# A change to a kernel

A Trainium2 kernel in raw Bass. Each change is traced through the code before it is run; then its result is given, and at the end why.

## The inputs

From the reference program:

~~~python
D_MODEL = 1024
BATCH = 1
SEQ = 256
DEPTH = 2
GRID_W = 64
CTX_LEN = 256
EPS = 1e-6
N_MOD = 6
MLA_HEADS = 4
Q_LORA = 256
KV_LORA = 128
QK_NOPE = 64
QK_ROPE = 32
V_HEAD = 64
MLA_WIDTH = MLA_HEADS * V_HEAD
MLA_SCALE = (QK_NOPE + QK_ROPE) ** -0.5
ROPE_THETA = 10000.0
Q_BLOCK = 128
SC_WIDTH = 256
SC_KERNEL = 3
SSD_HEADS = 8
SSD_HEAD_DIM = 64
SSD_WIDTH = SSD_HEADS * SSD_HEAD_DIM
SSD_GROUPS = 2
SSD_STATE = 64
SSD_CONV = 3
SSD_CHUNK = 128
SSD_GN = SSD_GROUPS * SSD_STATE
SSD_XBC = SSD_WIDTH + 2 * SSD_GN
D_MIX = MLA_WIDTH + SC_WIDTH + SSD_WIDTH
IN_MLA = Q_LORA + KV_LORA + QK_ROPE
IN_SC = 3 * SC_WIDTH
IN_SSD = SSD_WIDTH + SSD_XBC + 2 * SSD_HEADS
D_IN = IN_MLA + IN_SC + IN_SSD
D_FF = 4 * D_MODEL
HEAD_DIM = 64
PLE_DIM = 256
BLOCK = 128
N_MIXERS = 3
LN_EPS = 1e-5
DEEPNORM_ALPHA = (2 * DEPTH) ** 0.25
DEEPNORM_BETA = (8 * DEPTH) ** -0.25
A_GROUPS = ((128, 1), (512, 4), (2048, 16))
A_HEADS = D_MODEL // HEAD_DIM
A_WIDTH = A_HEADS * HEAD_DIM
def setup_inputs(seed=0):
    out = dict(first_inputs(seed))
    for name, value in second_inputs(seed + 1).items():
        if name != "x":
            out[name + "_2"] = value
    return out
def setup_inputs(seed=0):
    import zlib
    import numpy as np
    out = dict(_drawn_inputs(seed))
    spreads = {}
    factors = {'ctx': 4.209,
     'mla_q_norm': 8.0,
     'w_uq': 3.072,
     'mla_kv_norm': 8.0,
     'ssd_conv_b': 8.0,
     'ssd_d': 30.777,
     'b_sinks_2': 8.0,
     'ssd_a_log': 7.032,
     'ssd_dt_bias': 2.987,
     'ssd_norm': 3.229}
    for name, (base, spread) in spreads.items():
        noise = np.random.default_rng([zlib.crc32(name.encode()), seed]).standard_normal(out[name].shape)
        drawn = base * np.exp(spread * noise) if base else spread * noise
        out[name] = jnp.asarray(drawn.astype(out[name].dtype))
    for name, factor in factors.items():
        out[name] = (out[name] * factor).astype(out[name].dtype)
    return out
~~~

## The kernel

This version passes the check below. Parts that the changes do not touch are left out, as marked.

~~~python
import math
import numpy as np
import concourse.bass as bass
from concourse import mybir
F32 = mybir.dt.float32
F32R = mybir.dt.float32r
ALU = mybir.AluOpType
ACT = mybir.ActivationFunctionType
AX = mybir.AxisListType
P = 128
D = 1024
KC = D // P
SEQ = 256
# ... lines 14 to 34 left out
RAW_SLOTS, HALF_SLOTS = 3, 4
# ... lines 36 to 98 left out
    def tick(self, *keys):
        self.n += 1
        Signal.newest[0] = self
        for k in keys:
            self.mine[k] = self.n
        return self.sem, 1
    def at(self, key):
        return self.counts[key] if self.counts is not None else 1
# ... lines 107 to 109 left out
    def wait_ge(self, signal, value):
        if value > self.reached.get(signal.name, 0):
            self.reached[signal.name] = value
            self.engine.wait_ge(signal.sem, value)
class Unit:
    def __init__(self, kind, loads, n, key, id, blocks, x, t=None):
        self.kind, self.loads, self.n, self.key, self.id = kind, loads, n, key, id
# ... lines 117 to 120 left out
        self.sid = None
        self.by_k = key in [(0, 'kv'), (1, 'kv'), (0, 0, 0), (1, 0, 0)]
        self.alone = False
        self.bank = None
        self.halves = None
def build(nc, A, out, counts):
# ... lines 127 to 139 left out
    s_cos2 = signal("cos2")
# ... lines 141 to 227 left out
    s_rope2 = signal("rope2")
    s_rs = signal("rs")
    s_s2 = signal("s2")
    s_sc = signal("sc")
    s_sg = signal("sg")
    s_sh2 = signal("sh2")
    s_sin2 = signal("sin2")
# ... lines 235 to 275 left out
    def at(name, shape, offset, dt=F32):
        return nc.alloc_sbuf_tensor_at(name, shape, dt, offset=offset).ap()
# ... lines 278 to 300 left out
    rope = place("rope_sb", [P, 2, SEQ])
# ... lines 302 to 376 left out
    SH, RR, YA, AP_, AZ, AQ, AK, AV = [SH0, SH1], [RR0, RR1], [YA0, YA1], [AP0, AP1], [AZ0, AZ1], [AQ0, AQ1], [AK0, AK1], [AV0, AV1]
    banks = [nc.alloc_psum_tensor(f"bank{i}", [P, 512], F32).ap() for i in range(4)]
    wide = nc.alloc_psum_tensor("bank45", [P, 1024], F32).ap()
    banks += [wide[:, 0:512], wide[:, 512:1024]]
    wide_odd = nc.alloc_psum_tensor("bank67", [P, 1024], F32).ap()
# ... lines 382 to 392 left out
    units, steps = [], []
    def fm(w, rows, col, n, blocks, kind, key, x, t, between=None, more=()):
        cols = [(col, n), *more]
        n = sum(m for _, m in cols)
        loads, at_ = [], 0
        for c, m in cols:
            loads.append((0, 8 * n, at_, m, w[rows:rows + D, c:c + m].rearrange("(k p) n -> p k n", p=P)))
            at_ += m
        u = Unit(kind, loads, n, key, len(units), blocks, x, t)
        units.append(u)
        unit_steps(u, between)
    opened = []
# ... lines 405 to 427 left out
    two = [(0, P), (P, P)]
# ... lines 429 to 437 left out
    def lone_mod(l, m, bank=None):
        u = without_step(mod_units, l, m, m + 1)
        u.alone, u.bank = True, bank
        return u
    def w_in_units(l, opening):
# ... lines 443 to 446 left out
        fm(w, 0, COL_XBC + 512, 256, two, "win", (l, "bc"), x, [ALL] * 2)
        fm(w, 0, COL_XBC, 256, two, "win", (l, "xs0"), x, [ALL] * 2)
        steps.append(("mla_square", l))
        fm(w, 0, COL_XBC + 256, 256, two, "win", (l, "xs1"), x, [ALL] * 2)
        steps.append(("mla_norm", l))
        fm(w, 0, COL_GC, 256, two, "win", (l, "gc"), x, [t1] * 2)
        fm(w, 0, COL_VAL, 256, two, "win", (l, "val"), x, [t1] * 2)
# ... lines 454 to 456 left out
        fm(w, 0, COL_GB, 256, two, "win", (l, "gb"), x, [t1] * 2)
        fm(w, 0, COL_Z, 256, two, "win", (l, "z0"), x, [t1] * 2)
        steps.append(("ssd_cs", l))
        steps.append(("short_conv", l))
        fm(w, 0, COL_Z + 256, 256, two, "win", (l, "z1"), x, [t1] * 2)
# ... lines 462 to 480 left out
    steps.append(("split_hi", 1))
    steps.append(("mod_mm", m[2]))
    steps.append(("norm", 0, "mix", (0, 1), 1))
    steps.append(("split_to", 3))
# ... lines 485 to 508 left out
    for u in (u_kv, u_q):
        u.first_half_done = None
        u.halves = (3, 4)
        steps.append(("unit", u))
    fill = [(0, i) for i in range(8, 24)] + [(1, i) for i in range(0, 24)]
    def gap_units(first, second):
        u0 = without_step(*first)
# ... lines 516 to 519 left out
        u0.halves, u1.halves = (3, 4), (3, 4)
# ... lines 521 to 549 left out
    for l in range(LAYERS):
# ... lines 551 to 580 left out
        for i in range(4):
            fm(A["w_out"][l], 0, 256 * i, 256, two, "wout", (l, i), ("y", l), [t1] * 2)
            filler(40 if i == 0 else 0, (l, 20))
        steps.append(("mod_flush",))
        def ff1_unit(g, i):
            fm(A["w_ff1"][l], 0, g * D + 256 * i, 256, two, "ff1", (l, g, i), ("h", l, "ffn"), [t1] * 2)
# ... lines 587 to 593 left out
        steps.append(("mod_fuse", l, "g2"))
        for g in range(4):
            for i in range(2 if g == 0 else 0, 4):
                ff1_unit(g, i)
            for i in range(4):
                fm(A["w_ff2"][l], g * D, 256 * i, 256, two, "ff2", (l, g, i), ("f", l, g), [t1] * 2)
                filler(1, (l + 1, 8))
        steps.append(("mod_flush",))
        u0, u1, made = gap_units((kv_unit, 1), (q_unit, 1)) if l == 0 else (None, None, [])
        gap_post(l, "ffn", made)
    seq2 = [(0, SEQ)] * 2
    steps.append(("split2", 0))
    aw = A["a_w_in_2"][0]
# ... lines 607 to 631 stand in the diff
            for hq in range(4):
                us = [(3 * g * D + off + 256 * hq, "a" + what, g) for g in range(3) for what, off in (("q", 0), ("k", D))]
# ... lines 634 to 653 stand in the diff
        proj_unit(i, 1)
        steps.append(("ln", i))
        for j in range(4):
            fm(A["ple_w_gate_2"][i], 0, 256 * j, 256, two, "gate", (i, j), ("g2", i), seq2)
    steps.append(("out",))
    slot_due = [0] * RAW_SLOTS
    for u in units:
        slot_due[u.id % RAW_SLOTS] += 16 * len(u.loads)
        u.raw_due = slot_due[u.id % RAW_SLOTS]
    split_units = [u for u in units if u.kind != "mod"]
    for n, u in enumerate(split_units):
        u.sid = n
    for u in units:
        u.halves_next = 2 * sum(v.id <= u.id + 1 for v in split_units) - 1
        u.halves_ahead = u.halves_next + sum(v.id == u.id + 2 for v in split_units)
        if u.halves is not None:
            u.halves_next, u.halves_ahead = (2 * u.sid + n for n in u.halves)
    N_HALF = 2 * len(split_units)
    mods = [u.key for u in units if u.kind == "mod"]
    mod_no = {key: n for n, key in enumerate(mods)}
    last_win = {u.key[0]: u.id for u in units if u.kind == "win"}
    mla_last = {l: (l, MLA_HEADS - 1, 1) for l in range(LAYERS)}
    mod_step = {st[1].key: n for n, st in enumerate(steps) if st[0] in ("unit", "mod_mm") and st[1].kind == "mod"}
    def half_size(u):
        return 2 * u.n if u.kind == "proj" else 4 * u.n
    def segs(t):
        return [(s, slice(SEQ * s, SEQ * s + SEQ)) for s in (0, 1) if t[0] <= SEQ * s < t[1]]
# ... lines 681 to 686 left out
    def bc(ap, shape):
        return ap.broadcast_to(shape)
# ... lines 689 to 692 left out
    def parts(kind, l, which=None):
# ... lines 694 to 703 left out
    def both(b):
        return b.rearrange("p (b t) -> p b t", b=2)
    def x_parts(u):
        kind = u.x[0]
        if kind in ("h", "y", "f"):
# ... lines 709 to 712 left out
    def att_p(ip, e):
        i, p = ip
        if ip == (0, PAIRS - 1):
# ... lines 716 to 727 left out
    def _(engine):
        sp = Waits(engine)
        def load(dst, src, s):
            nc.sync.dma_start(dst, src).then_inc(s, 16)
        load(ident, A["k_ident"], vec_in)
        for name, (r, m) in VEC2.items():
            src = {"c": A["c"][0], "c_ctx": A["c_ctx"]}.get(name)
# ... lines 735 to 740 left out
        def rope_tables():
            load(rope, A["k_rope"], rope_in)
            load(axial, A["k_axial"], rope_in)
        def constant_tables():
            for name, dst in (("tri", tri), ("tri_neg", tri_neg), ("last", last)):
                load(dst, A["k_" + name], consts_in)
            load(sel[0:48], A["k_sel"], consts_in)
            for l in range(LAYERS):
                nc.sync.dma_start(dt_bias[:, l, :], A["ssd_dt_bias"][l].rearrange("a b -> (a b)").partition_broadcast(P)).then_inc(consts_in, 16)
                nc.sync.dma_start(a_log[:, l, :], A["ssd_a_log"][l].rearrange("a b -> (a b)").partition_broadcast(P)).then_inc(consts_in, 16)
                for odd in (0, 1):
                    with nc.allow_non_contiguous_dma(reason="eight values per layer"):
                        nc.sync.dma_start(d_skip[64 * odd:64 * odd + 64, l, :],
                                            A["ssd_d"][l].rearrange("(j two) -> two j", two=2)[odd].partition_broadcast(64)).then_inc(consts_in, 16)
# ... lines 755 to 758 left out
        for u in units:
            if u.key == (0, "bc"):
# ... lines 761 to 764 left out
            if u.id >= RAW_SLOTS:
                before = units[u.id - RAW_SLOTS]
                if before.kind == "mod":
                    sp.wait_ge(s_gemm, s_gemm.at(("blk", before.id, 0)))
                else:
                    sp.wait_ge(s_lo_ready, s_lo_ready.at(2 * before.sid + 1))
            for off, width, c, m, src in u.loads:
                dst = raw[u.id % RAW_SLOTS][:, off:off + width].rearrange("p (k n) -> p k n", n=u.n)
                with nc.allow_non_contiguous_dma(reason="sixteen columns of step sizes"):
                    load(dst[:, :, c:c + m], src, raw_in[u.id % RAW_SLOTS])
            if u.kind == "win" and u.key == (1, "kv"):
# ... lines 776 to 788 left out
    def _(engine):
# ... lines 790 to 801 left out
        def block_readers(u, bi):
            if u.key[1:] == ("kv",) and bi == 1:
# ... lines 804 to 806 left out
            if u.kind in ("aq", "ak"):
                return ((s_cos2, u.key + (u.kind,)),)
            if u.kind == "bkv":
                return ((s_cos2, u.key + ("kb",)),) if bi == 0 else ((s_vb2, bi - 1),)
            if u.kind == "gate" or u.kind == "ff1" and u.packed:
                return ((s_sg if u.kind == "gate" else s_relu, u.key),)
            signal = {"wout": s_y_copy, "ff1": s_relu, "ff2": s_f_add, "av": s_v2, "az": s_z2, "gate": s_sg, "out2": s_v32}[u.kind]
# ... lines 814 to 833 left out
        def unit(u, halves=(0, 1), only=None):
# ... lines 835 to 853 left out
            if u.kind == "proj":
                (xh, xl), t_at = x_parts(u)
                for half in halves:
                    s = (2 * u.sid + half) % HALF_SLOTS
                    pe.wait_ge(s_lo_ready, s_lo_ready.at(2 * u.sid + half))
# ... lines 859 to 864 left out
                    ins.then_inc(*s_gemm.tick(("blk", u.id, half), ("half", 2 * u.sid + half)))
# ... lines 866 to 868 left out
            for half in halves:
                s = (2 * u.sid + half) % HALF_SLOTS
                pe.wait_ge(s_lo_ready, s_lo_ready.at(2 * u.sid + half))
# ... lines 872 to 876 left out
                for bi, kk in turns:
# ... lines 878 to 880 left out
                    if half == 0 and kk == 0:
                        if u.packed and bi == 0:
                            both = next_bank((u.id, 0), *block_readers(u, 0), *block_readers(u, 1))
# ... lines 884 to 897 left out
                    first, final = k == 0 and not (u.packed and bi == 1), k == KC - 1
# ... lines 899 to 944 left out
        def mla_norm(l):
# ... lines 946 to 949 left out
            nc.tensor.matmul(b[:, 0:T], ones, RSM[:, 0, :], start=True, stop=True).then_inc(*s_mla_sum.tick(("mla", l, "kv")))
# ... lines 951 to 954 left out
        def mla_proj(l):
# ... lines 956 to 964 left out
            pe.wait_ge(s_mla_n, s_mla_n.at((l, "kv")))
# ... lines 966 to 1003 left out
        def ssd_dt(l):
            pe.wait_ge(s_u_out, s_u_out.at((l, "kv", "dt")))
# ... lines 1006 to 1110 left out
        def att2_scores(ip, part):
# ... lines 1112 to 1115 left out
            if i == 0 and part == 0:
                dst = [acquire(3 + 3 * e, (s_mx2, (ip, part, e))) for e in (0, 1)]
            elif i == 0:
                for b in range(4, 8):
                    acquire(b, (s_mx2, (ip, part, b // 6)))
                dst = [wide, wide_odd]
            elif part == 0:
                dst = [acquire(3 + 3 * e, (s_mx2, (ip, 1, e))) for e in (0, 1)]
            else:
                dst = [banks[3][:, P:], banks[6][:, P:]]
            n = P if part == 0 else SEQ
            for g in range(G):
                pe.wait_ge(s_rope2, s_rope2.at((i, p // 2, g, "aq", blk)))
                pe.wait_ge(s_rope2, s_rope2.at((i, p // 2, g, "ak", blk) if i == 0 else (1, 0, "kb", 0)))
# ... lines 1130 to 1135 left out
            ins.then_inc(*s_s2.tick((ip, part)))
        def att2_turn(ip):
# ... lines 1138 to 1140 left out
            dst = []
# ... lines 1142 to 1161 left out
        def att2_pv(ip):
# ... lines 1163 to 1208 left out
        for st in steps:
# ... lines 1210 to 1277 left out
    def _(engine):
# ... lines 1279 to 1299 left out
        def bank(u, bi):
            act.wait_ge(s_gemm, s_gemm.at(("blk", u.id, bi)))
            return banks[bank_of[(u.id, bi)]]
# ... lines 1303 to 1317 left out
        sh_turn = [0]
        def unit(u):
# ... lines 1320 to 1328 left out
            elif kind == "win":
# ... lines 1330 to 1340 left out
                for bi, (c0, m) in enumerate(u.blocks):
# ... lines 1342 to 1351 left out
                    elif part in ("q", "gc", "gb"):
                        dst = {"q": QC, "gc": GC, "gb": GB}[part]
                        f(dst[:, bi, t[0]:t[1]], ps, ACT.Copy).then_inc(*key(u.key + (bi,)))
# ... lines 1355 to 1374 left out
            elif kind == "ff1" and u.packed:
# ... lines 1376 to 1383 left out
                f(FX[:, 2 * i:2 * i + 2, :], both(R32[i % 2]), ACT.Square).then_inc(*s_fh.tick((l, g, 2 * i), (l, g, 2 * i + 1)))
# ... lines 1385 to 1407 left out
            elif kind in ("aq", "ak") or kind == "bkv":
# ... lines 1409 to 1411 left out
                if sh_turn[0] >= 2:
                    act.wait_ge(s_rope2, s_rope2.at(("n", sh_turn[0] - 2)))
# ... lines 1414 to 1416 left out
                ins.then_inc(*s_sh2.tick(key))
# ... lines 1418 to 1426 left out
            elif kind == "av":
                i, hq, g = u.key
                if hq >= 2:
                    act.wait_ge(s_o2, s_o2.at((i, 2 * (hq - 2) + 1)))
                f(AV[hq % 2][:, g, :, :], both(bank(u, 1)), ACT.Copy).then_inc(*s_v2.tick(u.key + (0,), u.key + (1,)))
            elif kind == "az":
                i, hq, g = u.key
                if hq >= 2:
                    act.wait_ge(s_ya, s_ya.at((i, 2 * (hq - 2) + 1)))
                f(AZ[hq % 2], both(bank(u, 1)), ACT.Silu).then_inc(*s_z2.tick(u.key + (0,), u.key + (1,)))
            elif kind == "proj":
                i, part = u.key
                for n in range(2):
# ... lines 1440 to 1442 left out
                    f(PJ[:, 2 * m:2 * m + 2, :], both(bank(u, n)), ACT.Copy).then_inc(*s_pj.tick((i, m)))
                splits(u.halves_ahead)
            elif kind == "gate":
# ... lines 1446 to 1448 left out
                f(SH[j % 2], both(bank(u, 1)), ACT.Sigmoid).then_inc(*s_sg.tick(u.key))
# ... lines 1450 to 1478 left out
        def half_root(summed, key, src, dst, eps):
            act.wait_ge(summed, summed.at(key))
            f(dst, src, ACT.Abs_reciprocal_sqrt, bias=eps_c[:, eps:eps + 1]).then_inc(*s_rs.tick(key))
# ... lines 1482 to 1657 left out
        def att2_turn(ip):
# ... lines 1659 to 1661 left out
            elif i == 1:
                act.wait_ge(s_o2, s_o2.at((0, PAIRS - 1)))
# ... lines 1664 to 1679 left out
        for st in steps:
            kind, args = st[0], st[1:]
# ... lines 1682 to 1692 left out
            elif kind in ("split_to", "split_hi"):
# ... lines 1694 to 1740 left out
            elif kind == "att2_first":
                att2_exp(*args, 0)
            elif kind == "att2_second":
                att2_exp(*args, 1)
            elif kind == "att2_turn":
                att2_turn(*args)
            elif kind == "att2_pv":
# ... lines 1748 to 1752 left out
            elif kind == "ln_sum":
                i = args[0]
                act.wait_ge(s_ln_total, s_ln_total.at((i, "mean")))
                f(SH[0][:, 0, :], banks[7][:, 0:SEQ], ACT.Copy, scale=1.0 / D).then_inc(*s_ln_stat.tick((i, "mean")))
# ... lines 1757 to 1759 left out
            elif kind == "ln":
                i = args[0]
                f(small[0:1, 60:61], small[0:1, 61:62], ACT.Abs_reciprocal_sqrt, bias=eps_c[0:1, 0:1])
                half_root(s_ln_total, ("ln", i), banks[7][:, 0:SEQ], SH[1][:, 0, :], 1)
# ... lines 1764 to 1775 left out
    def _(engine):
# ... lines 1777 to 1795 left out
            ins.then_inc(*s_dve_chain.tick(s_dve_chain.n))
            dve.wait_ge(*so_far())
        def bank(u, bi):
            dve.wait_ge(s_gemm, s_gemm.at(("blk", u.id, bi)))
            return banks[bank_of[(u.id, bi)]]
        def rest(dst, src, hi, ready):
            v.tensor_tensor(dst, src, hi.bitcast(F32), ALU.subtract).then_inc(*ready)
        def add_square(key, k, sl):
            dve.wait_ge(s_sq, s_sq.at(key + (k,)))
            if k == 0:
                ins = v.tensor_copy(ACC[:, sl], SQ[0][:, sl])
            else:
                dve.wait_ge(s_acc, s_acc.at(key + (k - 1,)))
                ins = v.tensor_tensor(ACC[:, sl], ACC[:, sl], SQ[k % 2][:, sl], ALU.add)
# ... lines 1810 to 1815 stand in the diff
            run_late()
            if u.kind != "proj":
                splits(u.halves_ahead)
            dve.wait_ge(*so_far())
            kind = u.kind
            if kind == "mod":
                n = mod_no[u.key]
                if n >= 2:
                    late.append(lambda: mod_flush(mods[n - 2]))
            elif kind == "win":
                l, part = u.key
                if part == "val" and u.packed:
                    b = bank(u, 1)
                    dve.wait_ge(s_u_out, s_u_out.at((l, "gc", 1)))
                    dve.wait_ge(s_pads, s_pads.at(l))
                    v.tensor_tensor(TP[:, :, 1, 1:257], both(b), GC[:, :, SEQ:T], ALU.mult).then_inc(*s_val.tick((l, "val", 0), (l, "val", 1)))
                elif part == "val":
                    for bi in (0, 1):
                        t = u.t[bi]
                        b = bank(u, bi)
# ... lines 1836 to 1841 left out
                elif part in ("bc", "xs0", "xs1"):
                    for bi in (0, 1):
                        j = 4 + bi if part == "bc" else 2 * int(part[2]) + bi
# ... lines 1845 to 1850 left out
            elif kind == "wout":
                l, i = u.key
                t = t_of(l)
                sl = slice(t[0], t[1])
                if u.packed:
                    v.tensor_copy(YM[:, 2 * i:2 * i + 2, sl], both(bank(u, 1))).then_inc(*s_y_copy.tick(u.key + (0,), u.key + (1,)))
                for bi in (0, 1):
                    m = 2 * i + bi
                    if not u.packed:
                        v.tensor_copy(YM[:, m, sl], bank(u, bi)[:, 0:t[1] - t[0]]).then_inc(*s_y_copy.tick(u.key + (bi,)))
                    if m < KC - 2:
                        late.append(lambda m=m: add_square(("p", l, "mix"), m, sl))
            elif kind == "ff1" and u.packed:
# ... lines 1864 to 1869 left out
                rest(FXL[:, 2 * i:2 * i + 2, :], both(FQ[i % 2]), FX[:, 2 * i:2 * i + 2, :], s_parts_f.tick(*keys))
            elif kind == "ff1":
                l, g, i = u.key
                t = t_of(l)
                sl = slice(t[0], t[1])
# ... lines 1875 to 1883 left out
            elif kind == "ff2":
                l, g, i = u.key
                t = t_of(l)
                sl = slice(t[0], t[1])
                for bi in (0, 1):
                    m = 2 * i + bi
                    if u.packed:
                        y, b, keys = YM[:, 2 * i:2 * i + 2, sl], both(bank(u, 1)), (u.key + (0,), u.key + (1,))
                    else:
                        y, b, keys = YM[:, m, sl], bank(u, bi)[:, 0:t[1] - t[0]], (u.key + (bi,),)
                    if bi == 0 or not u.packed:
                        if g == 0:
                            ins = v.tensor_copy(y, b)
                        else:
                            dve.wait_ge(s_f_add, s_f_add.at((l, g - 1, i, bi)))
                            ins = v.tensor_tensor(y, y, b, ALU.add)
                        ins.then_inc(*s_f_add.tick(*keys))
# ... lines 1901 to 1931 stand in the diff
                                       op0=ALU.mult, op1=ALU.add).then_inc(*s_v32.tick(u.key + (0,), u.key + (1,)))
                for bi in (0, 1):
                    m = 2 * j + bi
                    def add(i=i, m=m):
                        dve.wait_ge(s_v32, s_v32.at((i, m // 2, m % 2)))
                        total = RR[0][:, 0, :]
                        if m == 0:
                            ins = v.tensor_copy(total, V32[:, 0, :])
                        else:
                            dve.wait_ge(s_ln_acc, s_ln_acc.at((i, "mean", m - 1)))
                            ins = v.tensor_tensor(total, total, V32[:, m, :], ALU.add)
                        ins.then_inc(*s_ln_acc.tick((i, "mean", m), *([(i, "mean")] if m == KC - 1 else [])))
                    late.append(add)
            elif kind == "proj":
                splits(u.halves_ahead)
            elif kind == "gate":
                i, j = u.key
                m = slice(2 * j, 2 * j + 2)
# ... lines 1950 to 1952 left out
                v.tensor_tensor(RR[j % 2], SH[j % 2], PJ[:, m, :], ALU.mult).then_inc(*s_gmul.tick((i, j)))
                dve.wait_ge(s_gmul, s_gmul.at((i, j)))
                v.tensor_tensor(XT[:, m, SEQ:T], XT[:, m, SEQ:T], RR[j % 2], ALU.add).then_inc(*s_x2_new.tick((i, 2 * j), (i, 2 * j + 1)))
# ... lines 1956 to 1962 left out
        def conv(l, name, j, blocks, src, dst, signal, key, s0=0):
            dve.wait_ge(s_vt, s_vt.at(l))
            w = [vec(l, name, blocks * k + j) for k in range(3)]
            chain(v.tensor_scalar(dst, src[:, s0:2, 0:256], w[0], None, ALU.mult))
            chain(v.scalar_tensor_tensor(out=dst, in0=src[:, s0:2, 1:257], scalar=w[1], in1=dst, op0=ALU.mult, op1=ALU.add))
            ins = v.scalar_tensor_tensor(out=dst, in0=src[:, s0:2, 2:258], scalar=w[2], in1=dst, op0=ALU.mult, op1=ALU.add)
# ... lines 1969 to 1973 left out
        def mod_flush(key):
            if key in flushed:
                return
            flushed.add(key)
# ... lines 1978 to 1981 left out
        def mod_fuse(l, part):
# ... lines 1983 to 1986 left out
            chain(v.tensor_tensor(m, m, bc(vec(l, "b_mod", a, n).unsqueeze(2), [P, n, 2]), ALU.add))
            if part in ("mix", "ffn"):
                g = vec(l, "g_pre_mix" if part == "mix" else "g_pre_ffn", 0, KC)
                v.scalar_tensor_tensor(out=fA, in0=modT[l][:, a + KC:a + 2 * KC, :], scalar=1.0, in1=bc(g.unsqueeze(2), [P, KC, 2]),
                                       op0=ALU.add, op1=ALU.mult).then_inc(*s_fused.tick((l, part), *((l, part, j) for j in range(4))))
            else:
                g = vec(l, "g_post_mix" if part == "g1" else "g_post_ffn", 0, KC)
                v.tensor_tensor(fG, m, bc(g.unsqueeze(2), [P, KC, 2]), ALU.mult).then_inc(*s_fused.tick((l, part)))
        def fuse_pair(j):
# ... lines 1996 to 2000 left out
            chain(v.tensor_tensor(m, m, bc(b.unsqueeze(3), [P, 2, 2, 2]), ALU.add))
            v.scalar_tensor_tensor(out=fA[:, 2 * j:2 * j + 2, :], in0=modT[0][:, KC + 2 * j:KC + 2 * j + 2, :], scalar=1.0,
                                   in1=bc(vec(0, "g_pre_mix", 2 * j, 2).unsqueeze(2), [P, 2, 2]), op0=ALU.add, op1=ALU.mult)\
                .then_inc(*s_fused.tick((0, "mix", j)))
        def refine(key, src, h, tmp, eps):
            dve.wait_ge(s_rs, s_rs.at(key))
            chain(v.scalar_tensor_tensor(out=tmp, in0=h, scalar=-1.0, in1=h, op0=ALU.mult, op1=ALU.mult))
            chain(v.scalar_tensor_tensor(out=tmp, in0=src, scalar=4 * eps, in1=tmp, op0=ALU.add, op1=ALU.mult))
            v.scalar_tensor_tensor(out=h, in0=tmp, scalar=3.0, in1=h, op0=ALU.add, op1=ALU.mult).then_inc(*s_inv.tick(key))
        def norm_sum(l, which, u1=None):
            t = ALL if which == "mix" else t_of(l)
            sl = slice(t[0], t[1])
            if u1 is not None:
                splits(2 * u1.sid + 1)
            refine(("n", l, which), banks[7][:, 0:t[1] - t[0]], RS[:, sl], ACC[:, sl], EPS)
        def norm(l, which, some, upto=-1):
            t = ALL if which == "mix" else t_of(l)
            sl = slice(t[0], t[1])
            dve.wait_ge(s_inv, s_inv.at(("n", l, which)))
            a = 0 if which == "mix" else 3 * KC
            def low(a_, b_):
# ... lines 2022 to 2025 left out
                at_ = slice(sl.start - t0, sl.stop - t0)
# ... lines 2027 to 2029 left out
            for n, (a_, b_) in enumerate(groups):
# ... lines 2031 to 2033 left out
                v.tensor_tensor(x, XT[:, a_:b_, sl], bc(RS[:, sl].unsqueeze(1), [P, b_ - a_, sl.stop - sl.start]), ALU.mult)\
                    .then_inc(*s_xn.tick(*((l, "n", which, k) for k in range(a_, b_))))
                if t != ALL:
                    dve.wait_ge(s_xn, s_xn.at((l, "n", which, a_)))
                    dve.wait_ge(s_fused, s_fused.at((l, which, a_ // 2)))
                    for k in range(a_, b_):
                        ins = v.tensor_scalar(H32[k // 2 % 2][:, k % 2, sl], XN[k // 2 % 2][:, k % 2, sl], fA[:, k, 0:1], modT[l][:, a + k, 0:1],
                                              ALU.mult, ALU.add)
# ... lines 2042 to 2050 left out
        def post(l, which):
            run_late()
            t = t_of(l)
            sl = slice(t[0], t[1])
            refine(("p", l, which), banks[7][:, 0:t[1] - t[0]], RS[:, sl], ACC[:, sl], EPS)
            dve.wait_ge(s_inv, s_inv.at(("p", l, which)))
            for a_, b_ in ((0, 2), (2, 4), (4, 6), (6, 7), (7, 8)):
                dve.wait_ge(s_yg, s_yg.at((l, which, b_ - 1)))
                x = XN[a_ // 2 % 2][:, a_ % 2:a_ % 2 + b_ - a_, sl]
                chain(v.tensor_tensor(x, YM[:, a_:b_, sl], bc(RS[:, sl].unsqueeze(1), [P, b_ - a_, sl.stop - sl.start]), ALU.mult))
                v.tensor_tensor(XT[:, a_:b_, sl], XT[:, a_:b_, sl], x, ALU.add).then_inc(*s_x_new.tick(*((l, which, k) for k in range(a_, b_))))
# ... lines 2062 to 2064 left out
        def mla_norm(l):
            t = t_of(l)
            sl = slice(t[0], t[1])
            dve.wait_ge(s_u_out, s_u_out.at((l, "kv", 1)))
# ... lines 2069 to 2071 left out
            refine(("mla", l, "kv"), banks[3][:, 0:T], RSM[:, 1, :], TMP0, EPS)
            dve.wait_ge(s_inv, s_inv.at(("mla", l, "kv")))
            v.scalar_tensor_tensor(out=CK, in0=CK, scalar=vec(l, "mla_kv_norm"), in1=RSM[:, 1, :], op0=ALU.mult, op1=ALU.mult)\
                .then_inc(*s_mla_n.tick((l, "kv")))
# ... lines 2076 to 2081 left out
        def rotate(a, tmp, n):
            cos = bc(axial[64:96, 0:1, :], [32, n, SEQ])
            sin = bc(axial[64:96, 1:2, :], [32, n, SEQ])
# ... lines 2085 to 2087 left out
            chain(v.tensor_tensor(tmp, tmp, sin, ALU.mult))
            chain(v.tensor_tensor(a, a, cos, ALU.mult))
            chain(v.tensor_tensor(a, a, tmp, ALU.add))
# ... lines 2091 to 2124 left out
        def ssd_dt(l):
            dve.wait_ge(s_ssd_a, s_ssd_a.at((l, "dt")))
            ps = banks[5][:, 0:64].rearrange("p (c h) -> p c h", c=4)
            v.tensor_tensor(XR, ps, bc(dt_bias[:, l:l + 1, :], [P, 4, 16]), ALU.add).then_inc(*s_xr.tick(l))
# ... lines 2129 to 2161 left out
        def ssd_g(l):
# ... lines 2163 to 2165 left out
            for c, d in XW:
                v.tensor_tensor(XW[c, d].rearrange("p (h f) -> p h f", h=8), XTK[:, c, 0:512].rearrange("p (h f) -> p h f", h=8),
                                bc(WW[:, c, 8 * d:8 * d + 8].unsqueeze(2), [P, 8, 64]), ALU.mult).then_inc(*s_xw.tick((l, c, d)))
# ... lines 2169 to 2176 left out
        def ssd_rec(l):
            dve.wait_ge(s_dec, s_dec.at(l))
            dve.wait_ge(s_sin0, s_sin0.at(l))
            r = slice(0, 64)
            for a, b in ((1, 2), (2, 3)):
                dve.wait_ge(s_st, s_st.at((l, a)))
                chain(v.tensor_tensor(Sin[r, b, :].rearrange("p (h d) -> p h d", h=8), Sin[r, a, :].rearrange("p (h d) -> p h d", h=8),
                                      bc(DEC[r, a, :].unsqueeze(2), [64, 8, 64]), ALU.mult))
                ins = v.tensor_tensor(Sin[r, b, :], Sin[r, b, :], ST[r, a, :], ALU.add)
# ... lines 2186 to 2189 left out
        def ssd_head(l, h):
            cc = range(CHUNKS) if l == 0 else range(2, 4)
            t0 = cc[0] * P
            if 0 < h <= SSD_HEADS:
# ... lines 2194 to 2200 left out
                chain(v.tensor_tensor(m[:, t0:T].rearrange("p (c t) -> p c t", t=P), EE[0][g % 2][:, t0:T].rearrange("p (c t) -> p c t", t=P),
                                      bc(DT[:, cc[0]:CHUNKS, g:g + 1], [P, len(cc), P]), ALU.mult))
                dve.wait_ge(s_ee, s_ee.at((l, g, 1)))
                for c in cc:
                    ins = v.scalar_tensor_tensor(out=m[:, c * P:(c + 1) * P], in0=EE[1][g % 2][:, c * P:(c + 1) * P],
                                                 scalar=DT[:, c, 8 + g:9 + g], in1=m[:, c * P:(c + 1) * P], op0=ALU.mult, op1=ALU.add)
                ins.then_inc(*s_ssd_m.tick((l, g)))
            p = pair_of(h)
            if p is not None:
                dve.wait_ge(s_ssd_y, s_ssd_y.at((l, p)))
                v.scalar_tensor_tensor(out=YM[:, 4 + p, t0:T], in0=XC[:, p, t0:T], scalar=d_skip[:, l, p:p + 1],
                                       in1=banks[5 if p % 2 else 7][:, 0:T - t0], op0=ALU.mult, op1=ALU.add).then_inc(*s_ssd_ys.tick((l, p)))
# ... lines 2213 to 2224 left out
        def y_lo(l, k):
            t = t_of(l)
            sl = slice(t[0], t[1])
# ... lines 2228 to 2239 left out
        def att2_max(ip, part):
# ... lines 2241 to 2246 left out
            dve.wait_ge(s_s2, s_s2.at((ip, part if i == 0 else 1)))
            if part == 0 and p >= (1 if i == 0 else 6) and ip != (0, PAIRS - 1):
                dve.wait_ge(s_t2, s_t2.at(((i, p - 1), 2, 0) if i == 0 else ((i, p - 6), 0, 1)))
            for e in (0, 1):
# ... lines 2251 to 2255 left out
                v.tensor_tensor_reduce(out=att_p(ip, e)[:, a:a + n], in0=src[:, 0:n], in1=mask[:, a:a + n], scale=1.0, scalar=-3e38,
                                       op0=ALU.add, op1=ALU.max, accum_out=small[:, c:c + 1]).then_inc(*s_mx2.tick((ip, part, e)))
# ... lines 2258 to 2263 left out
            elif part == 1:
                for e in (0, 1):
                    cc = slice(c + 2 * e, c + 2 * e + 2)
# ... lines 2267 to 2272 left out
                v.tensor_tensor(small[:, sink:sink + 4].rearrange("p (e t) -> p e t", t=2), small[:, neg:neg + 4].rearrange("p (e t) -> p e t", t=2),
                                bc(sinks[:, 2 * p:2 * p + 2].unsqueeze(2), [P, 2, 2]), ALU.add).then_inc(*s_sk2.tick(ip))
            if part == 1:
                late.append(lambda: att2_scale(ip))
        def att2_scale(ip):
# ... lines 2278 to 2281 left out
            if i == 1:
                chain(v.tensor_tensor(small[:, total:total + 4], small[:, total:total + 4], small[:, sink:sink + 4], ALU.add))
            chain(v.reciprocal(small[:, inv:inv + 4], small[:, total:total + 4]))
            for e in (0, 1):
                p_ = att_p(ip, e)
                for part, (a, n) in enumerate(((0, G * P), (G * P, G * SEQ))):
# ... lines 2288 to 2306 left out
        for at_step, st in enumerate(steps):
            kind, args = st[0], st[1:]
            dve.wait_ge(*so_far())
            if kind == "unit":
                unit(args[0])
            elif kind == "silu_c":
                v.memset(cs, 0.0).then_inc(*s_cs_zero.tick(0))
                engine.wait_ge(vec_in, 16 * (1 + len(VEC2)))
                v.tensor_reduce(pick, ident.rearrange("p (q j) -> p j q", q=4)[:, 0:2, :], AX.X, ALU.add).then_inc(*s_pick.tick(0))
            elif kind == "mod_flush":
                for key in mods:
                    if at_step > mod_step[key] and key not in flushed:
                        mod_flush(key)
            elif kind == "mod_fuse":
                mod_fuse(*args)
            elif kind == "mod_col":
# ... lines 2323 to 2328 stand in the diff
                if args[1] == KC:
                    norm_sum(0, "mix")
            elif kind == "fuse_pair":
                fuse_pair(*args)
            elif kind == "consts":
                engine.wait_ge(consts_in, 16 * CONSTS)
                v.tensor_scalar(sinks8, sinks, 1.0 / SCALE, None, ALU.mult).then_inc(*s_sinks8.tick(0))
            elif kind == "norm":
                norm(*args)
            elif kind == "post":
                post(*args)
            elif kind == "mla_norm":
                run_late()
# ... lines 2342 to 2365 left out
            elif kind == "att2_first":
                att2_max(*args, 0)
            elif kind == "att2_second":
                att2_max(*args, 1)
            elif kind == "att2_turn":
                run_late()
            elif kind == "att2_pv":
# ... lines 2373 to 2378 left out
            elif kind == "ln_sum":
# ... lines 2380 to 2382 left out
                for k in range(KC):
                    v.tensor_tensor(V32[:, k, :], V32[:, k, :], SH[0][:, 0, :], ALU.subtract).then_inc(*s_ln_d.tick((i, k)))
            elif kind == "ln":
                i = args[0]
                refine(("ln", i), banks[7][:, 0:SEQ], SH[1][:, 0, :], RR[1][:, 0, :], LN_EPS)
                dve.wait_ge(s_inv, s_inv.at(("ln", i)))
                hi, lo = parts2("g2", i)
                for k in range(KC + 1):
                    if k < KC:
                        v.scalar_tensor_tensor(out=V32[:, k, :], in0=V32[:, k, :], scalar=vec2(f"ln_g{i}", k), in1=SH[1][:, 0, :],
                                               op0=ALU.mult, op1=ALU.mult).then_inc(*s_ln_v.tick((i, k)))
                    if k > 0:
                        dve.wait_ge(s_ln_v, s_ln_v.at((i, k - 1)))
                        dve.wait_ge(s_g2_hi, s_g2_hi.at((i, k - 1)))
                        v.scalar_tensor_tensor(out=lo[:, k - 1, :], in0=V32[:, k - 1, :], scalar=vec2(f"ln_b{i}", k - 1),
                                               in1=hi[:, k - 1, :].bitcast(F32), op0=ALU.add, op1=ALU.subtract)\
                            .then_inc(*s_parts_g2.tick((i, k - 1)))
    @ctx_block.gpsimd
    def _(engine):
# ... lines 2402 to 2415 left out
        for st in steps:
            kind, args = st[0], st[1:]
# ... lines 2418 to 2427 left out
            elif kind == "ssd_rec":
# ... lines 2429 to 2431 left out
                r = slice(64, 128)
                for a, b in ((0, 3), (3, 2)):
                    pool.wait_ge(*so_far())
                    nc.gpsimd.tensor_tensor(Sin[r, b, :].rearrange("p (h d) -> p h d", h=8), Sin[r, a, :].rearrange("p (h d) -> p h d", h=8),
                                            bc(DEC[r, a, :].unsqueeze(2), [64, 8, 64]), ALU.mult).then_inc(*s_rec_back.tick((l, "decayed", a)))
                    pool.wait_ge(s_rec_back, s_rec_back.at((l, "decayed", a)))
                    pool.wait_ge(s_st, s_st.at((l, a)))
                    nc.gpsimd.tensor_tensor(Sin[r, b, :], Sin[r, b, :], ST[r, a, :], ALU.add)\
# ... lines 2440 to 2466 left out
def kernel(**inputs):
# ... lines 2468 to 2472 left out
    def program(counts):
        nc = _bacc.Bacc("TRN2", target_bir_lowering=False, num_devices=1)
        arrays, A = {}, {}
        for name in _INS:
            a = _np.ascontiguousarray(inputs[name])
            arrays[f"in_{name}_dram"] = a
            A[name] = nc.dram_tensor(f"in_{name}_dram", a.shape, _mybir.dt.from_np(a.dtype), kind="ExternalInput").ap()
        for name, a in tables.items():
            arrays[f"k_{name}_dram"] = a
            A["k_" + name] = nc.dram_tensor(f"k_{name}_dram", a.shape, _mybir.dt.from_np(a.dtype), kind="ExternalInput").ap()
# ... lines 2483 to 2488 left out
~~~

## The check

Each version is built for the chip and then run in the instruction-level simulator with its race detector on. The run must end, and the outputs must be finite and agree with the reference within bounds. A version can fail by a data race, a semaphore race, a deadlock, NaN or inf, wrong values, a read of memory that it has not written, or a refusal by the build. The simulator fills memory that was never written with NaN and refuses most reads of bytes that still belong to an earlier tile.

## Change 1, to the kernel above

~~~diff
--- before.py
+++ after.py
@@ -607,25 +607,39 @@
     PAIRS = HEADS // 2
     a_slots = {}
     for p, at_units in enumerate(((7, 8, 11, 12), (12, 13, 16, 17), (17, 18, 21, 22), (22, 23, 26, 27),
-                                  (27, 28, 31, 32), (32, 33, 35, 36), (36, 37, 39, 40), (38, 40, 41, 41))):
+                                  (27, 28, 31, 32), (32, 33, 35, 36), (36.5, 37, 39, 40), (38, 40, 41, 41))):
         for kind, n in zip(("att2_first", "att2_second", "att2_turn", "att2_pv"), at_units):
             a_slots.setdefault(n, []).append((kind, (0, p)))
-    def a_step(n):
-        for kind in ("att2_turn", "att2_pv", "att2_first", "att2_second"):
-            for st in a_slots.get(n, []):
+    def next_sid():
+        return sum(u.kind != "mod" for u in units)
+    def a_step(n, kinds=("att2_turn", "split_hi", "att2_pv", "att2_first", "att2_second")):
+        here = a_slots.get(n, [])
+        for kind in kinds:
+            if kind == "split_hi" and here:
+                steps.append((kind, 2 * next_sid() + 3))
+            for st in here:
                 if st[0] == kind:
                     steps.append(st)
-    def a_tail():
-        a_step(41)
-    B_SCORES, B_TURN, B_PV = 6, 10, 12
+    def a_tail(first):
+        steps.append(("split_hi", 2 * first.sid + 4))
+        a_step(41, ("att2_turn",))
+        steps.append(("split_to", 2 * first.sid + 4))
+        a_step(41, ("att2_pv",))
+    def opened_three():
+        pass
+    b_slots = {}
+    for p, at_halves in enumerate(((5, 8, 9), (6, 9, 10), (8, 11, 12), (9, 12, 13), (10, 13, 14), (12, 15, 16), (13, 16, 17), (14, 17, 18))):
+        for kinds, n in zip((("att2_first", "att2_second"), ("att2_turn",), ("att2_pv",)), at_halves):
+            for kind in kinds:
+                b_slots.setdefault(n, []).append((kind, (1, p)))
     def b_step(n):
-        if 0 <= n - B_PV < PAIRS:
-            steps.append(("att2_pv", (1, n - B_PV)))
-        if 0 <= n - B_TURN < PAIRS:
-            steps.append(("att2_turn", (1, n - B_TURN)))
-        if 0 <= n - B_SCORES < PAIRS:
-            steps.append(("att2_first", (1, n - B_SCORES)))
-            steps.append(("att2_second", (1, n - B_SCORES)))
+        for kind in ("att2_pv", "att2_turn", "att2_first", "att2_second"):
+            for st in b_slots.get(n, []):
+                if st[0] == kind:
+                    steps.append(st)
+    def b_between(n):
+        steps.append(("split_hi", 2 * next_sid() + 2))
+        b_step(n)
     for i in range(LAYERS):
         x = ("x2", i)
         if i == 0:
@@ -634,20 +648,27 @@
                 us += [(9 * D + 256 * hq, "az", 0)] + [(3 * g * D + 2 * D + 256 * hq, "av", g) for g in range(3)]
                 for n, (col, kind, g) in enumerate(us):
                     a_step(10 * hq + n)
-                    fm(aw, 0, col, 256, two, kind, (i, hq, g), x, seq2)
+                    fm(aw, 0, col, 256, two, kind, (i, hq, g), x, seq2,
+                       (lambda: a_step(36.5, ("att2_first",))) if 10 * hq + n == 36 else None)
             a_step(40)
         else:
             src = A["b_w_in_2"][0]
             fm(src, 0, D, 256, [(0, P), (P, P)], "bkv", (i, 0), x, seq2)
             for n, (kind, hq) in enumerate([("aq", hq) for hq in range(4)] + [("az", hq) for hq in range(4)], 1):
                 fm(src, 0, 256 * hq + (D + 256 if kind == "az" else 0), 256, two, kind, (i, hq, 0), x, seq2,
-                   (lambda n=n: b_step(2 * n + 1)) if 2 * n + 1 > B_SCORES else None)
+                   lambda n=n: b_between(2 * n + 1))
+                units[-1].halves = (4, 4)
                 b_step(2 * n + 2)
+                if kind == "aq":
+                    steps.append(("rope", units[-1]))
         for j in range(4):
             fm(A["a_w_out_2" if i == 0 else "b_w_out_2"][0], 0, 256 * j, 256, two, "out2", (i, j), ("y2", i), seq2,
-               ("open", a_tail if i == 0 else "open", None, None)[j])
+               ("open", "open", opened_three, None)[j])
             if i == 1 and j == 0:
                 b_step(19)
+            if i == 0 and j == 1:
+                opened[0].sid = next_sid() - 2
+                a_tail(opened[0])
         steps.append(("p_split", i))
         steps.append(("ln_sum", i))
         proj_unit(i, 0)
@@ -1810,6 +1831,33 @@
             ins.then_inc(*s_acc.tick(key + (k,)))
         xp_turn = [0]
         sh_turn = [0]
+        def rope_unit(u):
+            kind = u.kind
+            n = sh_turn[0]
+            m = 2 if kind != "bkv" else 1
+            b = both(bank(u, m - 1))[:, 0:m, :]
+            key = u.key + ((kind,) if kind != "bkv" else ("kb",))
+            i, hq, g = (1, 0, 0) if kind == "bkv" else u.key
+            cos, sin = (bc(rope[:, w:w + 1, :], [P, m, SEQ]) for w in (0, 1))
+            sh, rr = SH[n % 2][:, 0:m, :], RR[n % 2][:, 0:m, :]
+            dve.wait_ge(s_sh2, s_sh2.at(key))
+            v.tensor_tensor(rr, b, cos, ALU.mult).then_inc(*s_cos2.tick(key))
+            v.tensor_tensor(sh, sh, sin, ALU.mult).then_inc(*s_sin2.tick(n))
+            dve.wait_ge(s_cos2, s_cos2.at(key))
+            dve.wait_ge(s_sin2, s_sin2.at(n))
+            if kind != "bkv":
+                if hq >= 2 and i == 0:
+                    dve.wait_ge(s_s2, s_s2.at(((i, 2 * (hq - 2) + 1), 1)))
+                dst = (AQ if kind == "aq" else AK)[hq % 2]
+                v.tensor_tensor(dst[:, g if i == 0 else hq // 2, :, :], rr, sh, ALU.add)\
+                    .then_inc(*s_rope2.tick(key + (0,), key + (1,), ("n", n)))
+            else:
+                for kv in (0, 1):
+                    for dup in (0, 1):
+                        r, o = slice(64 * kv, 64 * kv + 64), slice(64 * dup, 64 * dup + 64)
+                        ins = v.tensor_tensor(AK[0][o, 0, kv, :], rr[r, 0, :], sh[r, 0, :], ALU.add)
+                ins.then_inc(*s_rope2.tick(key + (0,), ("n", n)))
+            sh_turn[0] += 1
         def unit(u):
             splits(u.halves_next)
             dve.wait_ge(*so_far())
@@ -1901,31 +1949,8 @@
                     if g == 3 and m < KC - 2:
                         late.append(lambda m=m: add_square(("p", l, "ffn"), m, sl))
             elif kind in ("aq", "ak", "bkv"):
-                n = sh_turn[0]
-                m = 2 if kind != "bkv" else 1
-                b = both(bank(u, m - 1))[:, 0:m, :]
-                key = u.key + ((kind,) if kind != "bkv" else ("kb",))
-                i, hq, g = (1, 0, 0) if kind == "bkv" else u.key
-                cos, sin = (bc(rope[:, w:w + 1, :], [P, m, SEQ]) for w in (0, 1))
-                sh, rr = SH[n % 2][:, 0:m, :], RR[n % 2][:, 0:m, :]
-                dve.wait_ge(s_sh2, s_sh2.at(key))
-                v.tensor_tensor(rr, b, cos, ALU.mult).then_inc(*s_cos2.tick(key))
-                v.tensor_tensor(sh, sh, sin, ALU.mult).then_inc(*s_sin2.tick(n))
-                dve.wait_ge(s_cos2, s_cos2.at(key))
-                dve.wait_ge(s_sin2, s_sin2.at(n))
-                if kind != "bkv":
-                    if hq >= 2 and i == 0:
-                        dve.wait_ge(s_s2, s_s2.at(((i, 2 * (hq - 2) + 1), 1)))
-                    dst = (AQ if kind == "aq" else AK)[hq % 2]
-                    v.tensor_tensor(dst[:, g if i == 0 else hq // 2, :, :], rr, sh, ALU.add)\
-                        .then_inc(*s_rope2.tick(key + (0,), key + (1,), ("n", n)))
-                else:
-                    for kv in (0, 1):
-                        for dup in (0, 1):
-                            r, o = slice(64 * kv, 64 * kv + 64), slice(64 * dup, 64 * dup + 64)
-                            ins = v.tensor_tensor(AK[0][o, 0, kv, :], rr[r, 0, :], sh[r, 0, :], ALU.add)
-                    ins.then_inc(*s_rope2.tick(key + (0,), ("n", n)))
-                sh_turn[0] += 1
+                if kind != "aq" or u.key[0] == 0:
+                    rope_unit(u)
             elif kind == "out2":
                 i, j = u.key
                 v.scalar_tensor_tensor(out=V32[:, 2 * j:2 * j + 2, :], in0=XT[:, 2 * j:2 * j + 2, SEQ:T], scalar=ALPHA, in1=both(bank(u, 1)),
@@ -2323,6 +2348,8 @@
                 mod_flush(args[0].key)
             elif kind == "split_to":
                 splits(args[0])
+            elif kind == "rope":
+                rope_unit(*args)
             elif kind == "norm_sum":
                 norm_sum(*args)
             elif kind == "sum_part":
~~~

### Trace

1. The hunks in order.
 - The layer 0 table moves pair 6's `att2_first` from 36 to 36.5. `a_step` gains `split_hi` to `2 * next_sid() + 3`, and `a_tail(first)` splits to `2 * first.sid + 4`.
 - `b_slots` replaces `B_SCORES, B_TURN, B_PV = 6, 10, 12`. `b_between` adds a `split_hi`.
 - The layer 0 loop gives the unit at slot 36 a `between`.
 - Layer 1 sets `halves = (4, 4)` and appends `("rope", unit)` for each `aq`.
 - `out2` becomes open, open, `opened_three`, with `a_tail` after j == 1.
 - The rope code moves into `rope_unit`. Layer 1 `aq` skips it in `unit`, and the DVE loop gets a `rope` branch. Touched: SH, RR, AQ, AK; s_sh2, s_cos2, s_sin2, s_rope2.

2. `rope_unit` keeps the same operands and waits: `s_sh2`, then `s_cos2` and `s_sin2` before the add. The removed block's waits all reappear, including `s_s2` for layer 0 with hq >= 2. Operand legality is unchanged: VectorE reads one PSUM input `b` and one SBUF input. The `sh_turn` order stays bkv, aq0 to aq3, because each rope step follows its own unit and precedes the next one.

3. Is a late rope met too early by a score? `aq` hq sits at n = hq + 1 with slots 2n+1 (between), 2n+2, then rope.
 - Ropes therefore follow slots 4, 6, 8 and 10.
 - First uses: pair 0 at 5, pair 2 (hq 1) at 8, pair 4 (hq 2) at 10, pair 6 (hq 3) at 13.
 - Each comes after its rope in step order: 5 > 4, 8 > 6, 10 > 8, 13 > 10. The PE wait `s_rope2.at((i, p // 2, g, "aq", blk))` is met by an earlier DVE step.

4. Can ACT overwrite SH before the rope has read it? ACT waits `s_rope2.at(("n", sh_turn[0] - 2))` from turn 2 on. For aq2 that names aq0, whose rope follows slot 4, two units earlier. Order and data both hold.

5. Can delayed bank release block PE? A layer 1 `aq` bank is released by `s_cos2`, which now comes after slot 2n+2. Layer 1 scores acquire banks 3 and 6 (`3 + 3 * e`). If an aq result lay there, PE would wait for a rope that DVE reaches only after `att2_max`. Bank choice (`next_bank`) is left out. The printed score code takes banks 3 to 7, and three units are now opened together, which fits unit banks 0 to 2, but no printed line fixes it.

6. Split counts, with HALF_SLOTS 4.
 - A default unit of sid s, with no mod units after it, has halves_next 2s+3 and halves_ahead 2s+4. `norm_sum` splits to `2 * u1.sid + 1`, so the bound reads as inclusive. Half 2s+4 reuses the slot of half 2s.
 - `b_between` runs after `units.append(u)`, so `next_sid()` is s+1 and the target is 2s+4. Its slot's previous reader is half 2s, the one already run before the between.
 - `a_step` before a unit of sid s targets 2s+3, whose slot held 2s-1, the previous unit's last half.
 - At 36.5 only `("att2_first",)` is passed, so no 2s+5 target arises there.

7. `halves = (4, 4)`: DVE splits 2s+4 at the head of `unit`, waiting only for half 2s of the same unit. PE needs nothing from that DVE unit to run half 2s. The cycle is absent.

8. `out2`, with first sid s.
 - `opened[0].sid = next_sid() - 2` after j == 1 gives s, the value that the later numbering gives too.
 - In layer 0, `split_hi` and `split_to` to 2s+4 provide half 0 of the third unit.
 - In layer 1 the last az unit (sid s-1) splits to 2s+2. DVE in the first out2 unit runs `splits(u.halves_next)` to 2s+3 and `splits(u.halves_ahead)` to 2s+4 before it waits on `bank(u, 1)`. PE can therefore start the third first half. How `opened` is closed is left out.

9. Every pair is still issued. Layer 1 slots run 5 to 18, and n = 1 to 8 calls 3 to 18. `b_step(19)` is empty. Layer 0 key 36.5 is called from the unit at slot 36, which is `az` of hq 3 (index 6 after six q/k units). Its q and k come at 30 to 35, so the scores have their inputs. In layer 0, pair 6's first needs pair 5's turn at 35, which precedes 36.5.

10. Probability buffers in layer 1: pair 6 at 13 waits `s_t2.at(((i, p - 6), 0, 1))`, pair 0's turn at 8. Pair 7 at 14 waits for pair 1's turn at 9. Both are earlier steps.

11. Is the gate ready for `att2_pv`? ACT writes `AZ[hq % 2]` in `az` units at n = 5 to 8, slots 11 to 18. The new pv slots are 9, 10, 12, 13, 14, 16, 17, 18, where the old ones were 12 to 19. Pair 0's pv at 9 therefore precedes az0, and pairs 2 and 4 likewise precede az1 and az2. `s_ya` releases AZ, so the instruction behind it reads AZ.
 - If that instruction sits on DVE inside the pv step, DVE would wait for `s_z2` with az0's second half (2s0+11, bkv being s0) not yet split: a deadlock.
 - If the product is made elsewhere or later, two YA buffers suit the new spacing: pairs 0 and 1 before az0, pair 2 at 12 just after it.
 - The gating lines are left out. The suspicion stays open, unsupported by a printed wait.

12. AZ reuse: az2 (slots 15 and 16) waits `s_ya` of pair 1 (pv at 10), and az3 waits for pair 3 (pv at 13). Both are issued earlier. On races, layer 1 writes AQ[hq % 2] at index hq // 2, so the four hq use four distinct places. Layer 0's last readers were already awaited through `s_s2` in `att2_max` on DVE.

13. Weighing. The printed rope, split, SH and score orders close with exact counts. The riskiest new access is the delayed rope read of PSUM and SH: the bank is released by `s_cos2`, SH is closed by the `s_rope2` turn wait, and for the scores slots 4, 6, 8, 10 precede 5, 8, 10, 13. The one serious residue is pv ahead of az, which would be a deadlock if the hidden gate is in order on DVE or ACT. No printed line establishes that, so a pass is forecast with considerable doubt.

Verdict before the run: it passes the check (chance of passing: 57 in 100).

### Result

The version deadlocked.

~~~text
DeadlockException: Deadlock detected!
simulate(): machine quiescent with 7 timeline(s) still parked — deadlock:
  Core 0: DVE waits for ACT, ACT waits for DVE.
  Core 0: DVE is stuck at I-17756 (TensorTensor, kernel.py:2325): z2 (Sem238) is 4 and must be >= 5. ACT I-14216 (Activation, kernel.py:1457) would add 1, but comes 31 instructions after I-14170, where ACT is stuck; 3 more instructions would add to it.
  Core 0: ACT is stuck at I-14170 (Activation, kernel.py:1699): ya (Sem236) is 8 and must be >= 9. DVE I-17756 (TensorTensor, kernel.py:2325) would add 1, but DVE is stuck at it; 7 more instructions would add to it.
  Core 0: PE is stuck at I-10276 (EventSemaphore, just before kernel.py:1200): ya (Sem236) is 8 and must be >= 9. DVE I-17756 (TensorTensor, kernel.py:2325) would add 1, but DVE is stuck at it; 7 more instructions would add to it.
  Core 0: SP is stuck at I-650 (DMACopy, kernel.py:752): lo_ready (Sem151) is 295 and must be >= 296. DVE I-17786 (TensorTensor, kernel.py:1808) would add 1, but comes 24 instructions after I-17756, where DVE is stuck; 26 more instructions would add to it.
  Core 0: PL is stuck at I-18317 (EventSemaphore, just after kernel.py:2487): barrier_Pool_Activation_PE_DVE_SP_gather (Sem96) is 0 and must be >= 4. ACT I-18308 (Drain, just after kernel.py:1795) would add 1, but comes 175 instructions after I-14170, where ACT is stuck; 3 more instructions would add to it.
~~~

## Trying a fix

Step 11 found it. DVE's wait for z2 >= 5 is pair 0's `att2_pv` at slot 9, ahead of az0 (slots 11 and 12). ACT is likely parked on ya >= 9 in that pv too. The pv column of `b_slots` must follow each pair's az unit.

~~~diff
--- before.py
+++ after.py
@@ -629,5 +629,5 @@
         pass
     b_slots = {}
-    for p, at_halves in enumerate(((5, 8, 9), (6, 9, 10), (8, 11, 12), (9, 12, 13), (10, 13, 14), (12, 15, 16), (13, 16, 17), (14, 17, 18))):
+    for p, at_halves in enumerate(((5, 8, 12), (6, 9, 13), (8, 12, 14), (9, 13, 15), (10, 14, 16), (12, 15, 17), (13, 16, 18), (14, 17, 19))):
         for kinds, n in zip((("att2_first", "att2_second"), ("att2_turn",), ("att2_pv",)), at_halves):
             for kind in kinds:
~~~

Every pv now follows its gate: az0 to az3 end before slots 12, 14, 16 and 18. az2 and az3 still find pairs 1 and 3 issued, at 13 and 15. Turn p + 2 stays behind pv p, as in the passing version, so likely no third transposed buffer is needed. Slot 19 exists after the first out2 unit. Left-out bank waits, and layer 1's still untested three opened out2 units, are the remaining risk. Chance of passing: 77 in 100.

The patched version passed the check.

The pass confirms that putting each pv behind its gate cures the deadlock, and that the three opened `out2` units run in the simulator; it settles nothing about a chip. The patch takes back part of the change: every pv is again at its old slot, 12 to 19, although pairs 1, 3, 5 and 7 could keep the gate order one slot earlier. Moving turns 2 to 4 rests on a guess at left-out buffer lines, which the run does not test.

## Why change 1 failed

Each queue obeys its waits in order. DVE waits for `z2` >= 5, and the ACT instruction that would add it stands behind one where ACT waits for `ya` >= 9, which the stuck DVE instruction itself would add. Layer 0 ticks `s_z2` once for each of its four `az` units, so the fifth count is layer 1's az0; `ya` at 8 with 8 adds still to come fits layer 1's pair 0. The instructions inside `att2_pv` are left out, so their place in that step is read from these counts and from the patch. Before the change, `B_PV = 12` kept pair 0's pv behind az0. A chip would hang too (not run); the Trainium skill's page on debugging hangs lists unsatisfiable semaphore waits as a cause.

The trace in hindsight. Step 11 reached the right pair of events, then left them: "The suspicion stays open, unsupported by a printed wait." Step 13 forecast a pass with that open.

The printed code supported the suspicion. `act.wait_ge(s_ya, s_ya.at((i, 2 * (hq - 2) + 1)))` guards `AZ[hq % 2]`, which suggests that gate hq serves pairs 2hq and 2hq + 1. The removed schedule, `B_PV = 12`, put pairs 0, 2, 4 and 6 at slots 12, 14, 16 and 18. Those are exactly the slots of `b_step(2 * n + 2)` after the `az` units n = 5 to 8. A fit that tight called for treating the old slots as a dependency.

Step 11 also undercounts. It names pair 1 only as coming before az0, in its aside on the YA buffers, and it omits pairs 3 and 6, which run at 13 and 17, in the `between` of their own `az` unit. Only pairs 5 and 7 come after their gate's unit. Step 12 closes the AZ reuse with "Both are issued earlier", though pair 0's pv, which stands before both, cannot finish.

To carry over. When a change moves consumer steps earlier in a shared step list, map each consumer to the unit that produces every operand, gates included, and compare slots. If the old schedule met the producers' slots exactly, treat that as a dependency.
